# A change to a kernel

A Trainium2 kernel in raw Bass. Each change is traced through the code before it is run; then its result is given, and at the end why.

## The inputs

From the reference program:

~~~python
D_MODEL = 2048
BATCH = 1
SEQ = 256
DEPTH = 1
MLA_HEADS = 8
MLA_Q_RANK = 512
MLA_KV_RANK = 256
MLA_NOPE = 128
MLA_ROPE = 64
MLA_V = 128
ROPE_THETA = 10000.0
Q_BLOCK = 128
GLA_HEADS = 4
GLA_DK = D_MODEL // 2 // GLA_HEADS
GLA_DV = D_MODEL // GLA_HEADS
GLA_GATE_RANK = 16
GLA_TAU = 16.0
GLA_CHUNK = 64
D_FF = 5632
CONV_WIDTH = 3
EPS = 1e-6
IN_SIZES = (MLA_Q_RANK, MLA_KV_RANK, MLA_ROPE,
            GLA_HEADS * GLA_DK, GLA_HEADS * GLA_DK, GLA_HEADS * GLA_DV,
            GLA_GATE_RANK, GLA_HEADS * GLA_DV,
            D_MODEL, D_MODEL)
IN_OFFSETS = tuple(int(v) for v in np.cumsum(IN_SIZES)[:-1])
D_IN = int(sum(IN_SIZES))
kernel_name = 'hybrid_mla_gla_convffn_block'
_drawn_inputs = setup_inputs
def setup_inputs(seed: int = 0) -> dict:
    key = jax.random.key(seed)
    ks = jax.random.split(key, 24)
    def dense(k, shape):
        return jax.random.normal(k, (DEPTH,) + shape, jnp.float32) * (shape[0] ** -0.5)
    def gain(k, n):
        return 1.0 + 0.02 * jax.random.normal(k, (DEPTH, n), jnp.float32)
    def bias(k, n):
        return 0.01 * jax.random.normal(k, (DEPTH, n), jnp.float32)
    return {
        'x': jax.random.normal(ks[0], (BATCH, SEQ, D_MODEL), jnp.float32),
        'c': jax.random.normal(ks[1], (BATCH, D_MODEL), jnp.float32),
        'positions': jnp.broadcast_to(jnp.arange(SEQ, dtype=jnp.int32), (BATCH, SEQ)),
        'w_ada': dense(ks[2], (D_MODEL, 6 * D_MODEL)),
        'b_ada': bias(ks[3], 6 * D_MODEL),
        'g_pre_mix': gain(ks[4], D_MODEL),
        'w_in': dense(ks[5], (D_MODEL, D_IN)),
        'g_q_lat': gain(ks[6], MLA_Q_RANK),
        'w_q_up': dense(ks[7], (MLA_Q_RANK, MLA_HEADS * (MLA_NOPE + MLA_ROPE))),
        'g_kv_lat': gain(ks[8], MLA_KV_RANK),
        'w_kv_up': dense(ks[9], (MLA_KV_RANK, MLA_HEADS * (MLA_NOPE + MLA_V))),
        'w_gla_gate_up': dense(ks[10], (GLA_GATE_RANK, GLA_HEADS * GLA_DK)),
        'b_gla_gate': bias(ks[11], GLA_HEADS * GLA_DK),
        'g_gla_out': gain(ks[12], GLA_DV),
        'w_branch_a': dense(ks[13], (MLA_HEADS * MLA_V, D_MODEL)),
        'w_branch_b': dense(ks[14], (GLA_HEADS * GLA_DV, D_MODEL)),
        'w_mix_out': dense(ks[15], (D_MODEL, D_MODEL)),
        'g_post_mix': gain(ks[16], D_MODEL),
        'g_pre_ffn': gain(ks[17], D_MODEL),
        'w_ffn_up': dense(ks[18], (D_MODEL, 2 * D_FF)),
        'conv_w': jax.random.normal(ks[19], (DEPTH, CONV_WIDTH, 2 * D_FF), jnp.float32) * (CONV_WIDTH ** -0.5),
        'conv_b': bias(ks[20], 2 * D_FF),
        'w_ffn_down': dense(ks[21], (D_FF, D_MODEL)),
        'g_post_ffn': gain(ks[22], D_MODEL),
    }
def setup_inputs(seed=0):
    import zlib
    import numpy as np
    out = dict(_drawn_inputs(seed))
    spreads = {}
    factors = {'g_q_lat': 8.0,
     'g_kv_lat': 8.0,
     'b_gla_gate': 8.0,
     'g_gla_out': 27.17,
     'g_post_mix': 5.118,
     'g_pre_ffn': 13.495,
     'conv_b': 31.135,
     'g_post_ffn': 22.482}
    for name, (base, spread) in spreads.items():
        noise = np.random.default_rng([zlib.crc32(name.encode()), seed]).standard_normal(out[name].shape)
        drawn = base * np.exp(spread * noise) if base else spread * noise
        out[name] = __import__('jax').numpy.asarray(drawn.astype(out[name].dtype))
    for name, factor in factors.items():
        out[name] = (out[name] * factor).astype(out[name].dtype)
    return out
~~~

## The kernel

This version passes the check below. Parts that the changes do not touch are left out, as marked.

~~~python
from contextlib import ExitStack
import numpy as np
import concourse.bass as bass
from concourse import mybir
P = 128
F32 = mybir.dt.float32
F32R = mybir.dt.float32r
I32 = mybir.dt.int32
U8 = mybir.dt.uint8
ALU = mybir.AluOpType
ACT = mybir.ActivationFunctionType
AX = mybir.AxisListType.X
D = 2048
# ... lines 14 to 16 left out
NOPE, ROPE, VD = 128, 64, 128
# ... lines 18 to 23 left out
KT = D // P
# ... lines 25 to 37 left out
AC = 1024
RING = 4
ADA_BLOCK = D // P * (D // AC)
# ... lines 41 to 72 left out
def at_pair(kind, g=0, k0=None):
    return next(k for k, (i, m, _) in enumerate(PAIRS)
                if PASSES[i][:2] == (kind, g) and m == 0 and (k0 is None or PASSES[i][2] == k0))
# ... lines 76 to 78 left out
LAT = at_pair("qlat", 0, 12)
MLA = at_pair("gk", 1, 8)
GLA = MLA + 11
OUT = MLA + 21
ROWS = OUT + 24
FFN = at_pair("ffn")
HALVES = {"mix": 0, "down": 8}
OUT_PARTS = ((0, 0, 1024), (0, 1024, 1024), (1, 0, 512), (1, 512, 512), (1, 1024, 512), (1, 1536, 512))
BANKS = 4
GATE_BANKS = (7, 4)
def ada_schedule():
# ... lines 90 to 97 stand in the diff
        n[k] = 1
    for k in range(ROWS + 1, at_pair("mix") + 8):
        n[k] = 0 if PASSES[PAIRS[k][0]][0] == "bb" and PAIRS[k][1] == 3 else 1
    assert [sum(n[:31]), sum(n[31:GLA]), sum(n[GLA:ROWS]), sum(n[ROWS:])] == [48, 32, 32, 32]
# ... lines 102 to 125 left out
def build(nc, ap, out):
    (x, c, positions, w_ada, b_ada, g_pre_mix, w_in, g_q_lat, w_q_up, g_kv_lat, w_kv_up, w_gla_gate_up,
# ... lines 128 to 130 left out
    with ctx:
        def sb(name, shape, dt):
            return ctx.enter_context(nc.sbuf_tensor(name, shape, dt))
        def sem(name):
            return ctx.enter_context(nc.semaphore(name))
# ... lines 136 to 147 left out
        c_act = sb("c_act", [P, KT], F32)
        mod = sb("mod", [P, 6, KT], F32)
# ... lines 150 to 152 left out
        def at(kb, name, shape, dt, size_kb):
            words = 1
            for n in shape[1:]:
                words *= n
            assert words * 4 <= size_kb * 1024 and (kb + size_kb) * 1024 <= cap_kb, name
            with nc.sbuf_tensor(name + "_before", [P, max(kb, 0) * 256 + 8], F32):
                with nc.sbuf_tensor(name, shape, dt) as t:
                    pass
            return t
        ada = at(0, "ada", [P, RING, AC], F32, 16)
# ... lines 163 to 165 left out
        B = 16
        cap_kb = (B + 137) * 1024
        ht = at(B + 0, "ht", [P, KT, 2, S], F32R, 32)
        ot = at(B + 32, "ot", [P, H, 2, S], F32R, 16)
        og = at(B + 48, "og", [P, KT, S], F32, 16)
        v_gla = at(B + 64, "v_gla", [P, NT, GH * DV], F32, 16)
        q_gla = at(B + 80, "q_gla", [P, 8, S], F32, 8)
        k_gla = at(B + 88, "k_gla", [P, 8, S], F32, 8)
        x_tok = at(B + 48, "x_tok", [P, NT, D], F32, 16)
        xn_tok = at(B + 64, "xn_tok", [P, NT, D], F32, 16)
# ... lines 176 to 181 stand in the diff
        ang = at(B + 34, "ang", [P, S], F32, 1)
        turn = at(B + 35, "turn", [P, 2, S], F32, 2)
        red = at(B + 37, "red", [P, 2, S], F32, 2)
# ... lines 185 to 208 left out
        o_gla = at(B + 96, "o_gla", [P, KT, S], F32, 16)
        o_sq = at(B + 112, "o_sq", [P, 4, S], F32, 4)
        o_r = at(B + 128, "o_r", [P, GH, S], F32, 4)
        og_s = at(B + 0, "og_s", [P, KT, 2, S], F32R, 32)
        gate_a = at(B + 80, "gate_a", [P, KT, S], F32, 16)
        gate_b = at(B + 112, "gate_b", [P, KT, S], F32, 16)
        merged = at(B + 32, "merged", [P, KT, 2, S], F32R, 32)
# ... lines 216 to 220 left out
        h2_f = at(B + 32, "h2_f", [P, KT, S], F32, 16)
        junk_m = at(B + 112, "junk_m", [P, D], F32, 8)
        h2t = at(B + 0, "h2t", [P, KT, 2, S], F32R, 32)
# ... lines 224 to 228 left out
        ps = ctx.enter_context(nc.psum_tensor("ps", [P, 8, UC], F32))
        x_loaded, rows_loaded, const_loaded = [sem("x_loaded0"), sem("x_loaded1")], sem("rows_loaded"), sem("const_loaded")
        first_rows_loaded, masks_loaded = sem("first_rows_loaded"), sem("masks_loaded")
        pos_loaded = sem("pos_loaded")
        gate_w_loaded, post_loaded, x_again_loaded = sem("gate_w_loaded"), sem("post_loaded"), sem("x_again_loaded")
# ... lines 234 to 239 stand in the diff
        tile_half = sem("tile_half")
        tile_empty = sem("tile_empty")
        seeded = sem("seeded")
# ... lines 243 to 271 left out
        rms_y, x1_ready, ssq_1, sum_1, rms_1, recip_1, norm_0, norm_1, x1t_psum, h2_ready, h2_hi, h2_lo = (
            sem("rms_y"), sem("x1_ready"), sem("ssq_1"), sem("sum_1"), sem("rms_1"), sem("recip_1"), sem("norm_0"),
            sem("norm_1"), sem("x1t_psum"),
            sem("h2_ready"), sem("h2_hi"), sem("h2_lo"))
        conv_first, gelu_done, hid_ready, hid_hi, hid_lo = (
# ... lines 277 to 282 stand in the diff
        def spread(col, like):
            return col.to_broadcast(list(like.shape))
        class Steps:
            def __init__(self, eng, s):
# ... lines 287 to 294 left out
        def _(sp):
            def small(dst, src, loaded=rows_loaded):
                sp.dma_start(dst, src).then_inc(loaded, 16)
            def as_rows(v):
                return v.rearrange("(r c) -> r c", c=P)
            def load_unit(u, r, src):
                if not isinstance(u, int) or u >= RING:
                    sp.wait_ge(lo_done, u - (RING - 1))
                sp.dma_start(raw[:, r], src).then_inc(raw_loaded[r], 16)
# ... lines 304 to 307 left out
            def load_parts(kind, g, n, kt, r):
                if kind == "misc":
                    rs = w_in[kt * P:(kt + 2) * P, :].rearrange("(k p) n -> p k n", p=P)
                    sp.dma_start(raw[:, r, :, 0:320], rs[:, :, C_KV:C_KV + 320]).then_inc(raw_loaded[r], 16)
                    sp.dma_start(raw[:, r, :, 320:384], rs[:, :, C_KR:C_KR + ROPE]).then_inc(raw_loaded[r], 16)
                    sp.dma_start(raw[:, r, :, 384:512], rs[:, :, C_LR:C_LR + P]).then_inc(raw_loaded[r], 16)
                for k in range(2 if kind in ("qup", "kup", "vup") else 0):
                    if kind == "qup" and g < 2:
                        dst = raw[:, r, k, :].rearrange("p (h e) -> p h e", h=4)
                        src = qv[:, 2 * n + k, 4 * g:4 * g + 4, 0:NOPE]
                    elif kind == "qup":
                        dst = raw[:, r, k, :].rearrange("p (h e) -> p h e", h=H)
                        src = qv[:, 2 * n + k, :, NOPE:NOPE + ROPE]
                    else:
                        part = NOPE if kind == "vup" else 0
                        dst = raw[:, r, k, :].rearrange("p (h e) -> p h e", h=4)
                        src = kvv[:, k, 4 * n:4 * n + 4, part:part + P]
                    sp.dma_start(dst, src).then_inc(raw_loaded[r], 16)
# ... lines 326 to 328 left out
            def load_pair(k):
                i, m, _ = PAIRS[k]
                kind, g, k0, nu = PASSES[i]
                for n in range(2):
# ... lines 333 to 335 left out
                        load_unit(u, u % RING, two_kt(w, kt * P, col + g * UC))
                    else:
                        if u >= RING:
                            sp.wait_ge(lo_done, u - (RING - 1))
# ... lines 340 to 355 stand in the diff
            sp.dma_start(fixed[:], const_f).then_inc(const_loaded, 16)
            sp.dma_start(pos_i[:], positions[0:1, :].to_broadcast([P, S])).then_inc(pos_loaded, 16)
            for t in range(NT):
                sp.dma_start(x_tok[:, t], x[0, t * P:(t + 1) * P, :]).then_inc(x_loaded[t], 16)
# ... lines 360 to 371 left out
            sp.dma_start(masks_i[:, :, :].rearrange("p l n -> p (l n)"), const_m).then_inc(masks_loaded, 16)
            for k in range(FFN):
# ... lines 374 to 377 left out
                if k == MLA + 9:
                    sp.wait_ge(scores_ready, H)
                    sp.dma_start(w_gate[0:GR, :], w_gla_gate_up).then_inc(gate_w_loaded, 16)
                if k == MOD_3 + 4:
                    sp.wait_ge(acc_zero, 1)
                    sp.dma_start(acc[0:1, :], b_ada[0:1, 2 * D:3 * D]).then_inc(bias_loaded, 16)
                if k == OUT + 10:
                    sp.wait_ge(og_psum, 8)
                    sp.dma_start(gpost_m[:], g_post_mix[0:1, :].to_broadcast([P, D])).then_inc(post_loaded, 16)
                if k == at_pair("mix"):
                    sp.wait_ge(og_lo, 4)
                    sp.dma_start(x_again[:], x[0].rearrange("(t p) d -> p t d", p=P)).then_inc(x_again_loaded, 16)
            u0 = 2 * FFN
            with sp.Fori(0, FF // UC) as g:
# ... lines 392 to 396 left out
            for n in range(4):
                for j in range(22):
                    u = 2 * k0 + 22 * n + j
                    load_unit(u, u % RING, two_kt(w_ffn_down, 256 * j, UC * n))
                    if n == 0 and j == RING:
                        sp.wait_ge(tile_ready, t0)
                        sp.dma_start(gpost_f[:], g_post_ffn[0:1, :].to_broadcast([P, D])).then_inc(post_f_loaded, 16)
            for n, (t, c0, nc0) in enumerate(OUT_PARTS):
                sp.wait_ge(out_ready, n + 1)
                sp.dma_start(out[0, t * P:(t + 1) * P, c0:c0 + nc0], f_tok[:, t, c0:c0 + nc0]).then_inc(stored, 16)
            sp.wait_ge(stored, 16 * len(OUT_PARTS))
        @block.tensor
        def _(pe):
            mm = nc.tensor.matmul
            def tile_free(t, seed=None):
                if seed is not None:
# ... lines 413 to 415 left out
            def pace(still, bank):
                mm(ps[:, bank, 0:64], still[:, 1, 0, 0:P], still[:, 0, 0, 0:64], start=True, stop=True)
            def first_pair(moving):
                for j in range(2):
                    pe.wait_ge(lo_done, j + 1)
                    pe.wait_ge(h_lo, j + 1)
                    for b in range(2):
                        for f in range(2):
                            o = ps[:, b, f * S:(f + 1) * S]
                            cols = slice((2 * b + f) * P, (2 * b + f + 1) * P)
                            for k in range(2):
                                kt = 2 * j + k
                                mm(o, w_hi[:, j, k, cols], moving[:, kt, 0], start=f == 0 and kt == 0, stop=False,
                                   skip_group_check=True)
                                mm(o, w_hi[:, j, k, cols], moving[:, kt, 1], start=False, stop=False,
                                   skip_group_check=True)
                                ins = mm(o, w_lo[:, j, k, cols], moving[:, kt, 0], start=False, stop=kt == 3,
# ... lines 433 to 435 left out
            def busy(n):
                for _ in range(n):
                    mm(ps[:, 7, 0:P], ident, ident, start=True, stop=True)
            def feature_pair(u, t0, kt0, first, last, moving, slot, seed=None, moving_ready=None, bank0=None, paced=False,
                             side=None):
                pe.wait_ge(lo_done, u + 2)
# ... lines 442 to 455 stand in the diff
                            s = (slot + j) % RING
                            for k in range(2):
                                kt = kt0 + 2 * j + k
                                opens = first and seed is None and f == 0 and j == 0 and k == 0
                                stop = last and j == 1 and k == 1
                                mm(o, w_hi[:, s, k, cols], moving[:, kt, 0], start=opens, stop=False,
                                   skip_group_check=True)
                                mm(o, w_hi[:, s, k, cols], moving[:, kt, 1], start=False, stop=False,
                                   skip_group_check=True)
                                ins = mm(o, w_lo[:, s, k, cols], moving[:, kt, 0], start=False, stop=stop,
# ... lines 466 to 470 left out
            def token_pair(u, t0, kt0, first, last, still, slot, seed=None, still_lo=None, still_at=0, bank0=None):
                if still_lo is not None:
                    pe.wait_ge(still_lo, still_at)
                pe.wait_ge(lo_done, u + 2)
                bank0 = t0 % BANKS if bank0 is None else bank0
                for t in range(NT):
                    if first:
                        tile_free(t0 + t, None if seed is None else seed + t)
                    o = ps[:, bank0 + t, :]
                    for j in range(2):
                        s = (slot + j) % RING
                        for k in range(2):
                            kt = kt0 + 2 * j + k
                            tok = slice(t * P, (t + 1) * P)
                            opens = first and seed is None and j == 0 and k == 0
# ... lines 486 to 493 left out
            def kup(u, t0):
                pe.wait_ge(lo_done, u + 2)
                for n in range(8):
# ... lines 497 to 499 left out
                    o = ps[:, (t0 + n // 2) % BANKS, (n % 2) * S:(n % 2 + 1) * S]
# ... lines 501 to 508 left out
            def vup(u, t0):
                pe.wait_ge(lo_done, u + 2)
                for n in range(4):
# ... lines 512 to 515 left out
                    o = ps[:, (t0 + n) % BANKS, :]
# ... lines 517 to 521 left out
            def first_columns(q):
                pe.wait_ge(ada_used, KT * (q + 1))
                if q:
                    pe.wait_ge(mod_ready, 2 * q)
                for half in range(2):
                    for i in (2 * half, 2 * half + 1, 4 + 2 * half, 5 + 2 * half):
                        c0 = (q % 2) * AC + i * P
                        ins = mm(ps[:, 4 + 3 * half, i:i + 1], acc[:, c0:c0 + P], ones[:, 0:1], start=True, stop=True)
                    ins.then_inc(mod_psum, 1)
            def mod_columns(n, used):
                pe.wait_ge(ada_used, used)
                pe.wait_ge(mod_ready, n + 4)
                for i in range(KT):
# ... lines 535 to 597 left out
            def level(lv):
# ... lines 599 to 601 left out
                else:
                    pe.wait_ge(gate_pre, 8)
                    pe.wait_ge(ctx_lo, H)
                    pe.wait_ge(tile_empty, START[PAIRS[MLA][0]][0] + 2)
# ... lines 606 to 646 left out
            for b in range(8):
                if b == 6:
                    pe.wait_ge(c_ready, 1)
                for q in range(4):
                    kt, t = 2 * b + q // 2, q % 2
                    ins = nc.tensor.transpose(ps[:, b, q * P:(q + 1) * P], xn_tok[:, t, kt * P:(kt + 1) * P], ident[:])
# ... lines 653 to 661 stand in the diff
                kind, g, k0, nu = PASSES[i]
                u, t0, kt0 = 2 * k, START[i][0], k0 + 4 * m
                first, last = m == 0, m == nu // 2 - 1
# ... lines 665 to 685 left out
                else:
                    side = 7 if k == 2 else 5 if k in (12, 22, 32) or kind == "og" and k < LAT and g == 0 else None
                    feature_pair(u, t0, kt0, first, last, ht, slot, SEEDS[i], h_lo, None, kind in ("ga", "gb"), side)
# ... lines 689 to 697 left out
                if k == LAT + 1:
                    lat_sums()
                if k == MLA - 2:
                    rope_rotate()
                h = k - MLA
# ... lines 703 to 708 left out
                if k == MLA + 9:
                    gate_preact(0)
                if k == MLA + 10:
# ... lines 712 to 721 left out
                if k == MOD_3:
                    pe.wait_ge(gate_pre, 8)
                    mod_columns(4, 3 * ADA_BLOCK)
                if k == ROWS:
                    pe.wait_ge(og_rms, 1)
                    pe.wait_ge(og_copied, 8)
                    gate_rows(4 * ADA_BLOCK)
            pe.wait_ge(gg_ready, 1)
# ... lines 730 to 738 stand in the diff
                if b % 2 == 0:
                    pe.wait_ge(norm_0, (1, 2, 3, 5)[b // 2])
                    pe.wait_ge(norm_1, (1, 2, 3, 3)[b // 2])
                for q in range(4):
# ... lines 743 to 756 stand in the diff
                for n in range(2):
                    for m in range(11):
                        token_pair(u0 + 44 * g + 22 * n + 2 * m, t0 + 4 * g + 2 * n, 4 * m, m == 0, m == 10, hid,
                                   (u0 + 22 * n + 2 * m) % RING, None, hid_lo, 2 * m + 3, (t0 + 2 * n) % BANKS)
        @block.scalar
        def _(act):
# ... lines 763 to 767 left out
            def split(u, slot, loaded, free_sem, free_at):
                act.wait_ge(raw_loaded[slot], loaded)
                if free_sem is not None:
                    act.wait_ge(free_sem, free_at)
                A(w_hi[:, slot], raw[:, slot], ACT.Copy).then_inc(hi_done, 1)
            def split_pair(k):
                name, value = PAIRS[k - 2][2] if k >= 2 else (None, 0)
                for u in (2 * k, 2 * k + 1):
                    split(u, u % RING, total[u], None if name is None else SEM[name], value)
            def split_at(u0, j, t0, p0, nu=8, nt=2, g=None, per=8):
# ... lines 778 to 780 left out
                loaded = total[u] if g is None else total[u] + g * (16 * per // RING)
                free = ((pairs_used, p0 + (j - 2) // 2 + 1) if j < nu else (tile_ready, t0 + nt) if j < nu + 2
                        else (pairs_used, p0 + nu // 2 + (j - nu - 2) // 2))
                split(u, u % RING, loaded, *free)
            def two_tiles(bank):
                return ps[:, bank, :].rearrange("p (k t) -> p k t", k=2)
            def as_tile(t, dst):
                return two_tiles(t % BANKS) if len(dst.shape) == 3 else ps[:, t % BANKS, :]
# ... lines 789 to 791 left out
            def seed(t, src):
                act.wait_ge(tile_empty, t - 3)
                A(as_tile(t, src), src, ACT.Copy).then_inc(seeded, 1)
# ... lines 795 to 805 left out
            def seed_pass(i):
                kind, g, k0, _ = PASSES[i]
                if SEEDS[i] is None:
# ... lines 809 to 815 left out
            A(c_act[:], vec[:, V_C:V_C + KT], ACT.Silu).then_inc(c_ready, 1)
# ... lines 817 to 839 left out
            def lat_square():
                act.wait_ge(tile_empty, START[PAIRS[LAT][0]][0] + 2)
# ... lines 842 to 900 left out
            for k in range(FFN):
# ... lines 902 to 989 left out
                if kind == "bb" and last and g == 3:
                    nc.scalar.preload_act_table(ACT.Sqrt)
                    act.wait_ge(tile_empty, first_tile("mix"))
                    act.wait_ge(merged_lo, KT // 2)
# ... lines 994 to 1011 left out
            for b in range(0, 8, 2):
# ... lines 1013 to 1019 left out
                A(h2t[:, 2 * b:2 * b + 2, 0], h2_f[:, 2 * b:2 * b + 2], ACT.Copy).then_inc(h2_hi, 1)
                act.wait_ge(h2_ready, b // 2 + 1)
                A(h2t[:, 2 * b + 2:2 * b + 4, 0], h2_f[:, 2 * b + 2:2 * b + 4], ACT.Copy).then_inc(h2_hi, 1)
# ... lines 1023 to 1031 left out
            def ffn_group(g, with_ada):
                def split_ffn(part, j):
                    split_at(u0 + 8 * part, j, t0 + 4 * g + 2 * part, p0 + 6 * g + 3 * part, 8, 2, g, 16)
                def tap(part, n):
                    ft = part * (FF // P) + 4 * g + n
                    bank = (t0 + 2 * part + n // 2) % BANKS
# ... lines 1038 to 1053 left out
                def load_ada(n):
                    act.wait_ge(ada_used, a0 + 4 * g + n)
                    nc.scalar.dma_start(ada[:, 3], w_ada[bass.ds((2 * g + n // 2) * P, P), bass.ds(5 * D + n % 2 * AC, AC)])\
                        .then_inc(ada_loaded[3], 16)
# ... lines 1058 to 1089 left out
            for g in range(2):
                for n in range(2):
# ... lines 1092 to 1094 left out
                    for t in range(NT):
                        m, bank = 2 * n + t, (t0 + 2 * n + t) % BANKS
# ... lines 1097 to 1108 left out
        def _(dve):
# ... lines 1110 to 1121 left out
            def split_at(u0, j, g=None, per=8):
                u = u0 + 2 + j
                if u < UNITS:
# ... lines 1125 to 1137 stand in the diff
                dve.wait_ge(ada_used, a - 1)
                part = acc[:, half * AC:(half + 1) * AC]
                if isinstance(kt, int) and kt == 0 and a // ADA_BLOCK != 3:
                    ins = V.tensor_scalar(part, ada[:, slot], c_act[:, 0:1], None, ALU.mult)
                else:
                    ins = V.scalar_tensor_tensor(part, ada[:, slot], c_act[:, bass.ds(kt, 1)], part, ALU.mult, ALU.add)
                ins.then_inc(ada_used, 1)
            def two_tiles(bank):
                return ps[:, bank, :].rearrange("p (k t) -> p k t", k=2)
            def angles():
# ... lines 1148 to 1150 left out
                chain(V.tensor_scalar(ang[:], pos_f[:], inv_freq[:, 0:1], None, ALU.mult))
                round_c = 12582912.0
                V.tensor_scalar(turn[:, 0], ang[:], float(0.5 / np.pi), 0.25, ALU.mult, ALU.add)
                chain(V.tensor_scalar(turn[:, 1], ang[:], float(0.5 / np.pi), None, ALU.mult))
                chain(V.tensor_scalar(turn[:], turn[:], round_c, None, ALU.add))
                chain(V.tensor_scalar(turn[:], turn[:], -round_c, None, ALU.add))
                for n in range(2):
                    own.mark(V.scalar_tensor_tensor(red[:, n], turn[:, n], -6.28125, ang[:], ALU.mult, ALU.add))
                own.wait()
                for part in (-0.0019350051879882812, -3.019916050561733e-07):
                    chain(V.scalar_tensor_tensor(red[:], turn[:], part, red[:], ALU.mult, ALU.add))
                chain(V.tensor_scalar(red[:, 0], red[:, 0], float(np.pi / 2), None, ALU.add))
                V.tensor_scalar(red[:], red[:], 3.1415925, -3.1415925, ALU.min, ALU.max).then_inc(angle_ready, 1)
            dve.wait_ge(c_ready, 1)
            def take_first_mod(q, half):
                dve.wait_ge(mod_psum, 2 * q + half + 1)
                c0 = 4 * q + 2 * half
                for n in range(2):
                    own.mark(V.tensor_tensor(mod[:, n, c0:c0 + 2], ps[:, 4 + 3 * half, 4 * n + 2 * half:4 * n + 2 * half + 2],
                                             vec[:, V_BADA + n * KT + c0:V_BADA + n * KT + c0 + 2], ALU.add))
                own.wait()
                V.scalar_tensor_tensor(mod[:, 1, c0:c0 + 2], mod[:, 1, c0:c0 + 2], 1.0,
                                       vec[:, V_GPRE + c0:V_GPRE + c0 + 2], ALU.add, ALU.mult).then_inc(mod_ready, 1)
                dve.wait_ge(mod_ready, 2 * q + half + 1)
            def input_f(q, half):
                dve.wait_ge(xt_copied, 8)
                for i in range(2 * half, 2 * half + 2):
                    kt = 4 * q + i
                    ins = V.tensor_scalar(h_f[:, i], xn_t[:, kt], mod[:, 1, kt:kt + 1], mod[:, 0, kt:kt + 1],
                                          ALU.mult, ALU.add)
# ... lines 1181 to 1187 left out
            def take_mod(n, dst, base):
                dve.wait_ge(mod_psum, n + 5)
                return V.tensor_tensor(mod[:, dst], ps[:, 4, 0:KT], vec[:, base:base + KT], ALU.add)
            def lat_scale(n):
                dve.wait_ge(lat_rms, n + 1)
                chain(V.reciprocal(lat_r[:, 1 - n], lat_r[:, 1 - n]))
                for i in range(0 if n else 2, 2 if n else 6):
                    gain = V_GKV + i if i < 2 else V_GQ + i - 2
                    ins = V.scalar_tensor_tensor(lat[:, i], lat[:, i], vec[:, gain:gain + 1], lat_r[:, 1 - n], ALU.mult,
                                                 ALU.mult)
# ... lines 1198 to 1203 left out
            def rope():
                dve.wait_ge(table_ready, 2)
                dve.wait_ge(rot_ready, 1)
                for i in range(4):
                    V.tensor_tensor(rope_tmp[:, i % 2], ps[:, 4 + i // 2, (i % 2) * S:(i % 2 + 1) * S], sin_t[:], ALU.mult)
                    chain(V.tensor_tensor(q_rope[:, i], q_rope_in[:, i], cos_t[:], ALU.mult))
                    V.tensor_tensor(q_rope[:, i], q_rope[:, i], rope_tmp[:, i % 2], ALU.add).then_inc(rope_done, 1)
                V.tensor_tensor(rope_tmp[:, 0], ps[:, 6, 0:S], sin_t[:], ALU.mult)
                chain(V.tensor_tensor(k_rope[:], k_rope_in[:], cos_t[:], ALU.mult))
                V.tensor_tensor(k_rope[:], k_rope[:], rope_tmp[:, 0], ALU.add).then_inc(rope_done, 1)
            def mask_and_max(h):
# ... lines 1215 to 1222 left out
                chain(V.tensor_tensor(diagonal(probs[:, k]), diagonal(ps[:, 4]), bias, ALU.add))
                V.tensor_reduce(soft[:, k, 0:1], probs[:, k, 0:P], AX, ALU.max)
                chain(V.tensor_reduce(soft[:, k, 1:2], probs[:, k, P:3 * P], AX, ALU.max))
                V.tensor_scalar(soft[:, k, 0:2], soft[:, k, 0:2], -MLA_SCALE, None, ALU.mult).then_inc(max_ready, 1)
            def normalise(h):
# ... lines 1228 to 1230 left out
                V.tensor_scalar(probs[:, k, 0:P], probs[:, k, 0:P], soft[:, k, 4:5], None, ALU.mult)
                V.tensor_scalar(probs[:, k, P:3 * P], probs[:, k, P:3 * P], soft[:, k, 5:6], None, ALU.mult)\
# ... lines 1233 to 1236 left out
            def gate_bias(n):
                dve.wait_ge(gate_psum, n + 1)
                for i in range(4):
                    ft = 4 * n + i
                    V.tensor_scalar(suf[:, ft], ps[:, GATE_BANKS[i // 2], (i % 2) * S:(i % 2 + 1) * S],
                                    vec[:, V_BGLA + ft:V_BGLA + ft + 1], None, ALU.add).then_inc(gate_pre, 1)
# ... lines 1243 to 1254 left out
            def scan(lv):
                h = 1 << (lv - 1)
                p0, p1 = halves(pre, h)
                s0, _ = halves(suf, h)
# ... lines 1259 to 1261 left out
                V.tensor_tensor(s0, s0, spread(p1[:, :, h - 1:h], s0), ALU.add).then_inc(suffix_ready, 1)
                dve.wait_ge(suffix_ready, lv)
                V.tensor_tensor(p1, p1, spread(p0[:, :, h - 1:h], p1), ALU.add).then_inc(scan_ready, 1)
            def select(lv):
# ... lines 1266 to 1273 left out
                elif lv < LEVELS - 1:
# ... lines 1275 to 1278 left out
                    for b, dst in ((6, attn0[:, :, 0:P]), (7, attn1)):
                        for hd in range(GH):
                            src = ps[:, b, hd * P // 2:(hd + 1) * P // 2].rearrange("p (b h) -> p b h", h=h)
# ... lines 1282 to 1301 left out
            def og_fold(hd):
                dve.wait_ge(og_squared, hd + 1)
                V.tensor_tensor(o_sq[:, 0:2], o_sq[:, 0:2], o_sq[:, 2:4], ALU.add).then_inc(og_folded, 1)
                dve.wait_ge(og_folded, 2 * hd + 1)
                V.tensor_tensor(o_sq[:, 0], o_sq[:, 0], o_sq[:, 1], ALU.add).then_inc(og_folded, 1)
            def gate_gain(n, dst, gpost):
                dve.wait_ge(gate_row, n + 1)
                for b in range(4):
                    cols = slice(b * UC, (b + 1) * UC)
                    ins = V.tensor_tensor(dst[:, cols], ps[:, 4 + b, :], gpost[:, cols], ALU.mult)
# ... lines 1312 to 1328 left out
            for k in range(FFN):
# ... lines 1330 to 1335 left out
                if kind == "mix" and last:
                    for t in range(NT):
# ... lines 1338 to 1340 left out
                        if t == 1 and g == 3:
                            V.tensor_reduce(stat[:, 16:18], stat[:, 8:16].rearrange("p (t n) -> p t n", t=2), AX, ALU.add)\
                                .then_inc(sum_y, 1)
                        cols = slice(UC * g, UC * (g + 1))
                        V.tensor_tensor(x1[:, t, cols], ps[:, (t0 + t) % BANKS, :], gg_m[:, cols], ALU.mult)\
# ... lines 1346 to 1358 left out
                if k == LAT + 1:
# ... lines 1360 to 1362 left out
                if k == LAT + 2:
                    lat_scale(1)
                    lat_low(1)
                if k == MLA - 2:
                    rope()
                h = k - MLA
# ... lines 1369 to 1374 left out
                if k in (MLA + 9, MLA + 10):
                    gate_bias(k - MLA - 9)
# ... lines 1377 to 1391 left out
                if k == MOD_3:
                    take_mod(4, 3, V_BADA + 3 * KT).then_inc(mod_ready, 1)
                for a in range(ADA_BEFORE[k], ADA_BEFORE[k] + ADA_AT[k]):
                    if a == 3 * ADA_BLOCK:
                        dve.wait_ge(bias_loaded, 16)
# ... lines 1397 to 1403 stand in the diff
                    dve.wait_ge(tile_empty, first_tile("ba"))
                if kind == "ba" and last:
                    for b in range(2):
                        dve.wait_ge(tile_ready, t0 + b + 1)
                        dst = gate_a[:, 4 * g + 2 * b:4 * g + 2 * b + 2]
                        V.tensor_tensor(dst, two_tiles((t0 + b) % BANKS), dst, ALU.mult).then_inc(tile_empty, 1)
# ... lines 1410 to 1415 left out
                if kind == "bb" and last:
                    for b in range(2):
                        kts = slice(4 * g + 2 * b, 4 * g + 2 * b + 2)
                        dve.wait_ge(tile_ready, t0 + b + 1)
                        V.tensor_tensor(gate_b[:, kts], two_tiles((t0 + b) % BANKS), gate_b[:, kts], ALU.mult)\
                            .then_inc(tile_empty, 1)
                        dve.wait_ge(tile_empty, t0 + b + 1)
                        V.tensor_tensor(gate_b[:, kts], gate_b[:, kts], gate_a[:, kts], ALU.add).then_inc(merged_ready, 1)
# ... lines 1424 to 1432 left out
            for n in range(4):
                t, cols = n // 2, slice(n % 2 * AC, n % 2 * AC + AC)
                V.scalar_tensor_tensor(x1[:, t, cols], x1[:, t, cols], stat[:, 18 + t:19 + t], x_again[:, t, cols], ALU.mult,
                                       ALU.add).then_inc(x1_ready, 1)
            dve.wait_ge(x1_ready, 4)
            chain(take_mod(5, 4, V_BADA + 4 * KT))
            V.scalar_tensor_tensor(mod[:, 4], mod[:, 4], 1.0, vec[:, V_GFFN:V_GFFN + KT], ALU.add, ALU.mult)\
                .then_inc(mod_ready, 1)
            dve.wait_ge(ssq_1, 4)
            V.tensor_reduce(stat[:, 4:6], stat[:, 24:28].rearrange("p (t n) -> p t n", t=2), AX, ALU.add).then_inc(sum_1, 1)
# ... lines 1443 to 1445 left out
            for c, t in ((0, 0), (1, 0), (2, 0), (3, 0), (3, 1)):
                cols = slice(c * UC, (c + 1) * UC)
                V.tensor_scalar(xn1[:, t, cols], x1[:, t, cols], stat[:, 6 + t:7 + t], None, ALU.mult).then_inc(norm_0, 1)
            dve.wait_ge(mod_ready, 10)
            for b in range(1, 8, 2):
                dve.wait_ge(x1t_psum, b + 1)
                for k in range(2):
                    kt = 2 * b + k
                    ins = V.tensor_scalar(h2_f[:, kt], ps[:, b, k * S:(k + 1) * S], mod[:, 4, kt:kt + 1],
                                          mod[:, 3, kt:kt + 1], ALU.mult, ALU.add)
                ins.then_inc(h2_ready, 1)
                dve.wait_ge(h2_ready, b // 2 + 1)
                for q in (b - 1, b):
                    dve.wait_ge(h2_hi, q + 1)
                    ks = slice(2 * q, 2 * q + 2)
                    V.tensor_tensor(h2t[:, ks, 1], h2_f[:, ks], h2t[:, ks, 0].bitcast(F32), ALU.subtract)\
                        .then_inc(h2_lo, 1)
# ... lines 1463 to 1465 left out
            dve.wait_ge(ada_used, 5 * ADA_BLOCK)
# ... lines 1467 to 1469 left out
            u0, t0, a0 = 2 * FFN, first_tile("ffn"), 5 * ADA_BLOCK
            dve.wait_ge(bias_loaded, 32)
            n0 = own.n
            for j in range(2, 6):
                split_at(u0, j)
# ... lines 1475 to 1481 stand in the diff
                    dve.wait_ge(conv_first, 4 * g + 2 * part + b + 1)
                    for lag in (1, 2):
                        for f in range(2):
# ... lines 1485 to 1487 left out
                            ins = V.scalar_tensor_tensor(dst, ps[:, bank, f * S:(f + 1) * S - lag],
                                                         vec[:, bass.ds(V_CW + (2 - lag) * (2 * FF // P) + ft, 1)], dst,
                                                         ALU.mult, ALU.add)
# ... lines 1491 to 1495 left out
                def hidden(b):
                    dve.wait_ge(gelu_done, 2 * g + b + 1)
                    dve.wait_ge(tile_empty, t0 + 4 * g + 2 + b + 1)
                    V.tensor_tensor(hid_f[:, b], conv_a[:, 2 * b:2 * b + 2], conv_v[:, 2 * b:2 * b + 2], ALU.mult)\
# ... lines 1500 to 1537 left out
            def finish(t):
# ... lines 1539 to 1541 left out
                for part_t, c0, nc0 in OUT_PARTS:
                    if part_t == t:
                        part = f_tok[:, t, c0:c0 + nc0]
                        V.scalar_tensor_tensor(part, part, stat[:, 22 + t:23 + t], x1[:, t, c0:c0 + nc0], ALU.mult, ALU.add)\
                            .then_inc(out_ready, 1)
            for g in range(2):
                for n in range(2):
# ... lines 1549 to 1554 left out
                    for t in range(NT):
                        m, bank = 2 * n + t, (t0 + 2 * n + t) % BANKS
# ... lines 1557 to 1561 left out
                        if g and n:
                            V.tensor_reduce(stat[:, 20 + t:21 + t], stat[:, 8 + 4 * t:12 + 4 * t], AX, ALU.add)\
                                .then_inc(sum_f, 1)
                        V.tensor_tensor(f_tok[:, t, cols], ps[:, bank, :], gg_f[:, cols], ALU.mult)\
# ... lines 1566 to 1599 left out
~~~

## The check

Each version is built for the chip and then run in the instruction-level simulator with its race detector on. The run must end, and the outputs must be finite and agree with the reference within bounds. A version can fail by a data race, a semaphore race, a deadlock, NaN or inf, wrong values, a read of memory that it has not written, or a refusal by the build. The simulator fills memory that was never written with NaN and refuses most reads of bytes that still belong to an earlier tile. The race detector takes semaphore waits and drains, with what follows from them, as order. Queue order serves between TensorE's matmuls and transposes, except in the row-tile case below; on another engine it does not order a compute instruction's write after an earlier compute instruction's read, whatever the distance. It also counts as data races, when nothing orders them, two engines on one PSUM bank and 32-partition quadrant, reads included; two matmuls from different row tiles of one tiling mode into one bank and quadrant; and two Pool instructions in which different Q7 cores both read or both write the same 16 partitions, the cores being counted from each operand's start partition. A wait on an engine's compute instruction covers its earlier compute instructions. Most reads of SBUF or PSUM bytes last written under another tensor's name are refused, padding included.

## Change 1, to the kernel above

~~~diff
--- before.py
+++ after.py
@@ -90,8 +90,8 @@
     n = [0] * FFN
     for k in range(31):
         n[k] = 2 if k % 2 == 0 or k == 15 else 1
-    for k in range(33, MLA):
-        n[k] = 1
+    for k in range(32, MLA):
+        n[k] = 0 if k == LAT + 1 else 1
     for k in list(range(MLA, GLA)) + list(range(OUT, OUT + 8)):
         n[k] = 2
     for k in range(OUT + 8, ROWS):
@@ -176,6 +176,8 @@
         xn_t = at(B + 96, "xn_t", [P, KT, S], F32, 16)
         h_f = at(B + 112, "h_f", [P, 4, S], F32, 4)
         junk = at(B + 80, "junk", [P, D], F32, 8)
+        ada_first = at(B + 0, "ada_first", [P, 8, AC], F32, 32)
+        ada_next = at(B + 116, "ada_next", [P, 4, AC], F32, 16)
         rows = at(B + 88, "rows", [P, 5, P], F32, 3)
         pos_i = at(B + 32, "pos_i", [P, S], I32, 1)
         pos_f = at(B + 33, "pos_f", [P, S], F32, 1)
@@ -234,6 +236,7 @@
         post_f_loaded, bias_loaded, stored = sem("post_f_loaded"), sem("bias_loaded"), sem("stored")
         raw_loaded = [sem(f"raw_loaded{r}") for r in range(RING)]
         ada_loaded = [sem(f"ada_loaded{r}") for r in range(RING)]
+        first_loaded = [sem(f"first_loaded{a}") for a in range(KT)]
         hi_done, lo_done = sem("hi_done"), sem("lo_done")
         pairs_used = sem("pairs_used")
         tile_ready = sem("tile_ready")
@@ -277,6 +280,10 @@
             sem("conv_first"), sem("gelu_done"), sem("hid_ready"), sem("hid_hi"), sem("hid_lo"))
         sum_y, sum_f, rms_f, out_ready = sem("sum_y"), sem("sum_f"), sem("rms_f"), sem("out_ready")
         SEM = {"tile_ready": tile_ready, "pairs_used": pairs_used}
+        def ada_slot(a):
+            return ada_first[:, a] if a < 8 else ada_next[:, a - 8] if a < 12 else ada[:, a % RING]
+        def ada_count(a):
+            return 16 * (a // RING + 1 - KT // RING)
         def halves(t, h):
             v = t[:, :, :].rearrange("p d (b s h) -> p (d b) s h", s=2, h=h)
             return v[:, :, 0, :], v[:, :, 1, :]
@@ -340,16 +347,17 @@
                         load_parts(kind, g, n, kt, u % RING)
             def load_ada(a):
                 r = a % RING
-                if a >= RING:
+                loaded = first_loaded[a] if a < KT else ada_loaded[r]
+                if a >= KT:
                     sp.wait_ge(ada_used, a - (RING - 1))
                 if a < 2 * ADA_BLOCK:
                     q, kt = a // KT, a % KT
                     src = w_ada[kt * P:(kt + 1) * P, 0:2 * D].rearrange("p (b n) -> p b n", b=2)[:, :, q * UC:(q + 1) * UC]
-                    sp.dma_start(ada[:, r].rearrange("p (b n) -> p b n", b=2), src).then_inc(ada_loaded[r], 16)
+                    sp.dma_start(ada_slot(a).rearrange("p (b n) -> p b n", b=2), src).then_inc(loaded, 16)
                 else:
                     kt, half = a % ADA_BLOCK // 2, a % 2
                     c0 = ADA_ORDER[a // ADA_BLOCK] * D + half * AC
-                    sp.dma_start(ada[:, r], w_ada[kt * P:(kt + 1) * P, c0:c0 + AC]).then_inc(ada_loaded[r], 16)
+                    sp.dma_start(ada[:, r], w_ada[kt * P:(kt + 1) * P, c0:c0 + AC]).then_inc(loaded, 16)
             for dst0, v in ((96, c[0]), (0, b_ada[0]), (112, g_pre_mix[0])):
                 n = v.shape[0] // P
                 small(rows[dst0:dst0 + n, 0, :], as_rows(v), first_rows_loaded)
@@ -442,14 +450,14 @@
                 if moving_ready is not None:
                     pe.wait_ge(moving_ready, (kt0 // 4 + 1) * (1 if moving is og_s else 2))
                 bank0 = t0 % BANKS if bank0 is None else bank0
-                if side is not None:
-                    pace(moving, side)
                 for b in range(2):
                     if first:
                         tile_free(t0 + b, None if seed is None else seed + b)
                         if paced and b == 0:
                             pace(moving, bank0)
                     for f in range(2):
+                        if side is not None and b == 0 and f == 1:
+                            pace(moving, side)
                         o = ps[:, bank0 + b, f * S:(f + 1) * S]
                         cols = slice((2 * b + f) * P, (2 * b + f + 1) * P)
                         for j in range(2):
@@ -653,9 +661,9 @@
                 ins.then_inc(xt_psum, 1)
             pe.wait_ge(xt_copied, 8)
             pe.wait_ge(setup_done, 2)
-            for a in range(9, 16):
+            for a in range(10, 16):
                 pe.wait_ge(ada_used, a)
-                busy(3)
+                busy(5)
             first_columns(0)
             for k in range(FFN):
                 i, m, _ = PAIRS[k]
@@ -730,9 +738,9 @@
             mod_columns(5, 5 * ADA_BLOCK)
             for n in range(4):
                 pe.wait_ge(x1_ready, n + 1)
-                busy(5)
+                busy(3)
             pe.wait_ge(ssq_1, 4)
-            busy(5)
+            busy(3)
             pe.wait_ge(tile_empty, first_tile("ffn"))
             pe.wait_ge(mod_ready, 10)
             for b in range(8):
@@ -743,14 +751,14 @@
                     kt, t = 2 * b + q // 2, q % 2
                     ins = nc.tensor.transpose(ps[:, b, q * P:(q + 1) * P], xn1[:, t, kt * P:(kt + 1) * P], ident[:])
                 ins.then_inc(x1t_psum, 1)
-            pe.wait_ge(h2_hi, 4)
-            pe.wait_ge(h2_ready, 2)
+            pe.wait_ge(h2_hi, 1)
+            pe.wait_ge(h2_ready, 1)
             u0, t0, s0 = 2 * FFN, first_tile("ffn"), 2 * FFN % RING
             with pe.Fori(0, 11) as g:
                 for part in range(2):
                     for m in range(4):
                         feature_pair(u0 + 16 * g + 8 * part + 2 * m, t0 + 4 * g + 2 * part, 4 * m, m == 0, m == 3, h2t,
-                                     (s0 + 2 * m) % RING, None, h2_lo, (t0 + 2 * part) % BANKS, part == 0)
+                                     (s0 + 2 * m) % RING, None, h2_lo, (t0 + 2 * part) % BANKS, part == 1)
             gate_rows(6 * ADA_BLOCK)
             u0, t0 = 2 * at_pair("down"), first_tile("down")
             with pe.Fori(0, 2) as g:
@@ -1125,13 +1133,16 @@
                     split(u if g is None else u + per * g, u % RING)
             def first_ada(a):
                 q, kt = a // KT, a % KT
-                dve.wait_ge(ada_loaded[a % RING], 16 * (a // RING + 1))
+                if a < KT:
+                    dve.wait_ge(first_loaded[a], 16)
+                else:
+                    dve.wait_ge(ada_loaded[a % RING], ada_count(a))
                 part = acc[:, q % 2 * AC:q % 2 * AC + AC]
                 if kt == 0:
-                    ins = V.tensor_scalar(part, ada[:, a % RING], c_act[:, 0:1], None, ALU.mult)
+                    ins = V.tensor_scalar(part, ada_slot(a), c_act[:, 0:1], None, ALU.mult)
                 else:
                     dve.wait_ge(ada_used, a)
-                    ins = V.scalar_tensor_tensor(part, ada[:, a % RING], c_act[:, kt:kt + 1], part, ALU.mult, ALU.add)
+                    ins = V.scalar_tensor_tensor(part, ada_slot(a), c_act[:, kt:kt + 1], part, ALU.mult, ALU.add)
                 ins.then_inc(ada_used, 1)
             def ada_unit(a, slot, kt, half, loaded):
                 dve.wait_ge(ada_loaded[slot], loaded)
@@ -1397,7 +1408,7 @@
                     if a < 2 * ADA_BLOCK:
                         first_ada(a)
                     else:
-                        ada_unit(a, a % RING, a % ADA_BLOCK // 2, a % 2, 16 * (a // RING + 1))
+                        ada_unit(a, a % RING, a % ADA_BLOCK // 2, a % 2, ada_count(a))
                 if k - OUT in (2, 4, 6, 8):
                     og_fold((k - OUT) // 2 - 1)
                 if (kind, g) == ("gb", 3) and last:
@@ -1475,7 +1486,7 @@
             def ffn_group(g, with_ada):
                 own.n = n0 + 8 * g
                 def late_ada(n):
-                    ada_unit(a0 + 4 * g + n, 3, 2 * g + n // 2, n % 2, 16 * (a0 // RING + 4 * g + n + 1))
+                    ada_unit(a0 + 4 * g + n, 3, 2 * g + n // 2, n % 2, ada_count(a0) + 16 * (4 * g + n))
                 def taps(part, b):
                     conv = conv_a if part == 0 else conv_v
                     bank = (t0 + 2 * part + b) % BANKS
~~~

### Trace

1. Hunks, in order.
 - `ada_schedule`: k=32 gains a unit and k=LAT+1 loses one.
 - New views `ada_first` (B+0, 32 KB) and `ada_next` (B+116, 16 KB).
 - 16 semaphores `first_loaded`.
 - Helpers `ada_slot`, `ada_count`.
 - `load_ada`: new destinations, semaphores and wait threshold.
 - `feature_pair`: side `pace` moves to b=0, f=1.
 - `busy` counts change (bank 7).
 - FFN entry waits `h2_hi` 4→1, `h2_ready` 2→1; paced part 0→1.
 - DVE `first_ada`, `ada_unit`, `late_ada`: new counts.

2. Schedule sum. ADA_BLOCK = 16·2 = 32. The range 33..MLA-1 gave MLA-33 units; the new one gives MLA-32 less one at LAT+1, the same number if LAT+1 lies in 32..MLA-1. From the assertion, MLA-33+22 = 32, so MLA = 43. `lat_scale(1)` at LAT+2 comes before `rope` at 41, and `side` names k=32 beside `k < LAT`, which fits LAT+1 inside the range. The assert holds on that reading.

3. Does the earlier a=64 at k=32 overwrite `acc` too soon? a=64 has half 0 and writes `acc[:, 0:AC]`, last read by `first_columns(2)` (q%2=0). DVE passes `dve.wait_ge(mod_psum, 2 * q + half + 1)` for q=2 before the fourth quarter. The other half, read by `first_columns(3)`, is written by a=65, at k=33 or later. The sum n[:31]=48 makes q=3's units complete at k=30. The line placing `take_first_mod(3, ...)` is left out; the fourth-quarter pairs up to LAT need its result, so nothing printed puts it after k=33.

4. Ring arithmetic. a=0..7 go to `ada_first`, 8..11 to `ada_next`, 12..15 to `ada[:, 0..3]`. Each has its own semaphore, which reaches 16 once. a=16: slot 0, SP waits `ada_used` ≥ 13, so a=12 has been read. DVE waits `ada_loaded[0]` ≥ 16·(4+1-4) = 16, the first increment on it. a=19: `ada_used` ≥ 16, slot 3, count 16. a=159: 16·(39+1-4) = 576 on slot 3. Late units: `ada_count(160)` = 16·37 = 592 at 4g+n=0, 608 next, each 16 above the last. The ACT-issued `ada[:, 3]` DMA increments the same semaphore after `act.wait_ge(ada_used, a0 + 4 * g + n)`. The counts agree, and no DMA increment can stand in for another.

5. Space and bytes. B=16, so `ada_next` ends at 148 KB against 153 KB; 4·1024·4 = 16 KB and 8·1024·4 = 32 KB match the sizes. `ada_first` covers B+0..B+32; `pos_i` starts at B+32, so it is only adjacent. `ada_next` starts exactly where `h_f` ends (B+116). Among the printed start-up tensors, x_tok, xn_tok, junk, rows and xn_t lie elsewhere. Lines 185 to 208 are left out.

6. `ht` shares B+0..B+32 with `ada_first`. Could an `ht` write meet a pending read or DMA? `ht` needs `mod`, hence `mod_psum`, hence PE's `pe.wait_ge(ada_used, KT * (q + 1))` = 16. That covers all eight DVE reads of `ada_first`, and each read waited for its DMA through `first_loaded[a]`. DVE's own later writes are ordered through the same PE round trip, not by queue order. Each read is under the name that wrote the bytes. Later `gate_b`, `o_sq` and `o_r` follow in the same way over `ada_next`.

7. Unguarded DMAs for a<16: removing `ada_used` waits leaves fewer waits on SP, so no new cycle arises. All 16 destinations are distinct, so no load overwrites another's data.

8. Moved `pace`. For k=2 it writes `ps[:, 7, 0:64]`, over columns left by `first_columns(0)`. The pair first waits `h_lo`, derived after `take_first_mod(0, 1)` read bank 7, so the DVE read is finished. At 12, 32 and `og` g=0 with `k < LAT` it writes bank 5, outside banks 0-3 of tiles. As the Trainium skill's PSUM page states, `first_mm` clears bits only in its own bank and quadrants, so the open group in bank0 keeps its partial sum. Later uses of bank 5 (`rope_rotate` and others) come after on PE.

9. FFN pacing at part 1: `pace(moving, bank0)` runs after `tile_free(t0 + b)`, then the opening matmul of f=0 has start=True in that bank, so the paced data is discarded. `h2_lo` ≥ 2 was waited for first, so kt 0 and 1 are written.

10. FFN entry. Transposes fill banks 0-7; ACT reads even banks, DVE odd. The old waits covered banks 0-3 (ACT b=0,2; DVE b=1,3). Now `h2_hi` ≥ 1 and `h2_ready` ≥ 1 cover banks 0 and 1. The first pair also waits `h2_lo` ≥ 2, which says the same plus both hi copies. Which banks come first? `bank0 = (t0 + 2 * part) % BANKS`. With t0%4=0: part 0 uses banks 0 and 1, closed. Its m=1 pair waits `h2_lo` ≥ 4, after DVE's b=3 read and after `h2_hi` 4, thus banks 2 and 3 are read before part 1. With t0%4=2, m=0 would write banks 2 and 3 while they are being read: a bank conflict.

11. Parity of `first_tile("ffn")`; `PASSES` is left out. Pairs: 22 groups of w_in at 4 pairs = 88, qup 3, kup 1, vup 1, ba 8, bb 16, mix 16: total 133, with mix at 117. The count 124-88-4 = 32 confirms it. Pairs 43..60 hold 18, which suits nine second-half passes, leaving five groups split in quarters. The remaining unknown is how many of the nine first halves are split as well, s. Passes = 56+9+s in units of two tiles (kup and vup counted as two each). Schedule steps land at k=10, 20, 30; ten pairs in the first quarter give s=5, and 70 passes = 140 tiles, t0%4=0. Twelve pairs give s=7, also 0 modulo 4. This is inferred, not shown.

12. `busy` reductions only remove bank 7 matmuls; the `ada_used` wait for 9 is implied by those for 10 and 16. Gaps close no ordering.

13. Weighing: counts, aliasing and pacing close. The riskiest access is the first FFN matmul into banks just transposed, closed by `pe.wait_ge(moving_ready, ...)` with h2_lo ≥ 2 if t0%4=0, which the tally supports. Second is `ada_next` against unseen start-up tensors. The forecast is a pass, with a PSUM bank conflict as the main alternative.

Verdict before the run: it passes the check (chance of passing: 70 in 100).

### Result

The version passed the check. It also gave the right result on a Trainium2 chip.

## Why change 1 passed

A near version deadlocked:

~~~text
DeadlockException: Deadlock detected!
simulate(): machine quiescent with 5 timeline(s) still parked — deadlock:
  Core 0: DVE waits for ACT, ACT waits for DVE.
  The program has branches, so an instruction said to be still to come may never run.
  Core 0: DVE is stuck at I-12927 (RegisterAlu, just before kernel.py:1154): ada_loaded3 (Sem120) is 592 and must be >= 656. ACT I-10475 (DMACopy, kernel.py:1064) adds 16 on each pass of its loop, and ACT is stuck in that loop at I-13714; 3 more instructions would add to it.
[cut]
~~~

From that version to this one (the hunks that bear on the fault; 6 others are left out):

~~~diff
--- before.py
+++ after.py
@@ -1487,5 +1487,5 @@
                 own.n = n0 + 8 * g
                 def late_ada(n):
-                    ada_unit(a0 + 4 * g + n, 3, 2 * g + n // 2, n % 2, 16 * (a0 // RING + 4 * g + n + 1))
+                    ada_unit(a0 + 4 * g + n, 3, 2 * g + n // 2, n % 2, ada_count(a0) + 16 * (4 * g + n))
                 def taps(part, b):
                     conv = conv_a if part == 0 else conv_v
~~~

The place most easily broken is the shared count on `ada_loaded[3]`. The first KT = 16 loads now increment `first_loaded[a]`, so each of the four ring semaphores loses four increments, or 64. Slot 3 is then loaded by SP for a = 19, 23, ..., 159: 36 loads, which is 576. ACT's first late DMA in its `load_ada(n)` adds 16, giving 592.

This version asks for `ada_count(a0) + 16 * (4 * g + n)`. With a0 = 160 that is 16 * (40 + 1 - 4) = 592 at 4g+n = 0, exactly the value reached.

The near version kept `16 * (a0 // RING + 4 * g + n + 1)`, which is 16 * 41 = 656. Its message shows `ada_loaded3` at 592 and needing 656. ACT's next late load stands behind `act.wait_ge(ada_used, a0 + 4 * g + n)`, which only DVE can advance, so DVE and ACT wait on each other.

The deciding rule comes from the code and the message: a wait's threshold must not exceed the increments that can really reach that semaphore before the wait is passed. The six other differing hunks are not printed; the line above the diff sets them apart from those that bear on the fault.

The trace in hindsight. Step 4 decided it: its 576, 592 and 608 recount correctly.

Step 6 is false in "`gate_b`, `o_sq` and `o_r` follow in the same way over `ada_next`": `o_sq` covers B+112 to B+116 and ends where `ada_next` starts.

Step 12 is false in "only remove bank 7 matmuls": at start-up 7 * 3 = 21 become 6 * 5 = 30; only the x1 part falls, from 25 to 15. The added ones follow `xt_copied` 8.

Step 11 guesses the pass splits, steps 2 and 3 infer the place of LAT and of `take_first_mod(3, ...)`, and step 5 leaves lines unseen. The pass settles, for the simulator, the doubts over banks 2 and 3 at FFN entry and over start-up aliasing; the chip's right result agrees.

To carry over. When some loads move from a shared semaphore to their own, recompute every later threshold on the shared one, including those for loads issued by another engine. Check the last old wait and the first late one with real numbers.
